# A change to a kernel

A Trainium2 kernel in Tile. Each change is traced through the code before it is run; then its result is given, and at the end why.

## The inputs

From the reference program:

~~~python
D_MODEL = 1024
BATCH = 1
SEQ = 1024
DEPTH = 1
D_MIX = D_MODEL
D_RWKV = D_MIX // 2
D_CONV = D_MIX - D_RWKV
HEAD_DIM = 64
N_RWKV_HEADS = D_RWKV // HEAD_DIM
N_CONV_GROUPS = D_CONV // HEAD_DIM
W_LORA = 32
A_LORA = 32
V_LORA = 32
G_LORA = 96
CONV_WIDTH = 31
FFN_CONV_WIDTH = 3
D_FF = 2816
GLU_COLS = 2 * D_CONV
RWKV_COLS = 3 * D_RWKV + W_LORA + A_LORA + G_LORA
COLS_FIRST = GLU_COLS + RWKV_COLS
COLS_REST = COLS_FIRST + V_LORA
RMS_EPS = 1e-6
LN_EPS = 1e-5
GN_EPS = 64e-5
kernel_name = "rwkv7_conformer_hymba_convffn_trunk"
_drawn_inputs = setup_inputs
def setup_inputs(seed: int = 0) -> dict:
    key = jax.random.key(seed)
    ks = iter(jax.random.split(key, 40))
    f32 = jnp.float32
    def nrm(shape, scale):
        return jax.random.normal(next(ks), shape, f32) * scale
    def unif(shape, lo, hi):
        return jax.random.uniform(next(ks), shape, f32, lo, hi)
    L, Lr = DEPTH, DEPTH - 1
    return {
        "x": nrm((BATCH, SEQ, D_MODEL), 1.0),
        "w_in_first": nrm((D_MODEL, COLS_FIRST), D_MODEL ** -0.5),
        "mu_first": unif((RWKV_COLS,), 0.0, 1.0),
        "w_in_rest": nrm((Lr, D_MODEL, COLS_REST), D_MODEL ** -0.5),
        "mu_rest": unif((Lr, RWKV_COLS + V_LORA), 0.0, 1.0),
        "vres_v0": nrm((Lr, D_RWKV), 0.5),
        "vres_up": nrm((Lr, V_LORA, D_RWKV), 0.1),
        "decay_w0": unif((L, D_RWKV), -6.0, 1.0),
        "decay_up": nrm((L, W_LORA, D_RWKV), 0.1),
        "iclr_a0": nrm((L, D_RWKV), 0.5),
        "iclr_up": nrm((L, A_LORA, D_RWKV), 0.1),
        "gate_up": nrm((L, G_LORA, D_RWKV), G_LORA ** -0.5),
        "k_k": 0.85 + nrm((L, D_RWKV), 0.05),
        "k_a": 1.0 + nrm((L, D_RWKV), 0.05),
        "r_k": nrm((L, N_RWKV_HEADS, HEAD_DIM), 0.1),
        "lnx_g": 1.0 + nrm((L, D_RWKV), 0.05),
        "lnx_b": nrm((L, D_RWKV), 0.01),
        "cconv_w": nrm((L, CONV_WIDTH, D_CONV), CONV_WIDTH ** -0.5),
        "cconv_b": nrm((L, D_CONV), 0.01),
        "cln_g": 1.0 + nrm((L, D_CONV), 0.05),
        "cln_b": nrm((L, D_CONV), 0.01),
        "w_out": nrm((L, D_MIX, D_MODEL), D_MIX ** -0.5),
        "norm_pre_mix": 1.0 + nrm((L, D_MODEL), 0.05),
        "norm_post_mix": 1.0 + nrm((L, D_MODEL), 0.05),
        "norm_pre_ffn": 1.0 + nrm((L, D_MODEL), 0.05),
        "norm_post_ffn": 1.0 + nrm((L, D_MODEL), 0.05),
        "ffn_up": nrm((L, D_MODEL, 2 * D_FF), D_MODEL ** -0.5),
        "ffn_conv_w": nrm((L, FFN_CONV_WIDTH, 2 * D_FF), FFN_CONV_WIDTH ** -0.5),
        "ffn_conv_b": nrm((L, 2 * D_FF), 0.01),
        "ffn_down": nrm((L, D_FF, D_MODEL), D_FF ** -0.5),
    }
def setup_inputs(seed=0):
    import zlib
    import numpy as np
    out = dict(_drawn_inputs(seed))
    spreads = {}
    factors = {'decay_up': 3.732, 'lnx_b': 8.0, 'cconv_b': 4.803, 'cln_b': 8.0, 'ffn_conv_b': 7.022}
    for name, (base, spread) in spreads.items():
        noise = np.random.default_rng([zlib.crc32(name.encode()), seed]).standard_normal(out[name].shape)
        drawn = base * np.exp(spread * noise) if base else spread * noise
        out[name] = __import__('jax').numpy.asarray(drawn.astype(out[name].dtype))
    for name, factor in factors.items():
        out[name] = (out[name] * factor).astype(out[name].dtype)
    return out
~~~

## The kernel

This version passes the check below. Parts that the changes do not touch are left out, as marked.

~~~python
import math
from contextlib import ExitStack, contextmanager
from itertools import islice
from types import SimpleNamespace
import numpy as np
import concourse.bacc as bacc
import concourse.bass as bass
import concourse.mybir as mybir
import concourse.tile as tile
from concourse.bass_utils import run_bass_kernel_spmd
F32 = mybir.dt.float32
F32R = mybir.dt.float32r
BF16 = mybir.dt.bfloat16
AF = mybir.ActivationFunctionType
ALU = mybir.AluOpType
AX = mybir.AxisListType
PSUM = bass.MemoryType.PSUM
DRAM = bass.MemoryType.DRAM
P = 128
SEQ = 1024
D = 1024
KT = D // P
HALF = 512
QUARTER = 256
CH = 64
NCH = QUARTER // CH
NH = 8
D_RWKV = 512
D_CONV = 512
W_LORA = 32
A_LORA = 32
G_LORA = 96
CONV_W = 31
D_FF = 2816
FT = D_FF // P
GLU = 2 * D_CONV
RMS_EPS = 1e-6
LN_EPS = 1e-5
GN_EPS = 64e-5
DECAY = math.exp(-0.5)
BUFS = {"v": 2, "gd": 1, "pt": 4, "kk": 1, "l8": 5, "ca": 6, "ck": 6, "r": 2,
        "bvg": 2, "mixr": 1, "co": 6, "c": 4, "t2": 2, "ct": 1}
EARLY, EVERY = 8, 3
PRIO = {"top": 500, "rwkv": 1000, "norm": 200000, "conv": 300000, "proj": 400000}
PARAMS = [
    ("mu_r", 4), ("mu_k", 4), ("mu_v", 4), ("mu_wa", 1), ("mu_g", 1),
    ("k_k", 4), ("k_a", 4), ("r_k", 4), ("lnx_g", 4), ("lnx_b", 4),
    ("w0", 4), ("a0", 4), ("cb", 4), ("cln_g", 4), ("cln_b", 4),
    ("pre_mix", 8), ("pre_ffn", 8), ("cw", 4 * CONV_W),
    ("fw", 3 * 2 * FT), ("fb", 2 * FT),
]
POFF = {}
_o = 0
for _n, _c in PARAMS:
    POFF[_n] = _o
    _o += _c
NPAR = _o
CONSTS = [("ident", 128), ("blk", 128), ("mask", 65), ("scan", 256)]
COFF = {}
_o = 0
for _n, _c in CONSTS:
    COFF[_n] = (_o, _o + _c)
    _o += _c
NCONST = _o
def constants():
    c = np.zeros((P, NCONST), np.float32)
    def put(name, v):
        c[:, COFF[name][0]:COFF[name][1]] = v
    i = np.arange(P)
    put("ident", np.eye(P))
    put("blk", (i[:, None] // 64) == (i[None, :] // 64))
    put("mask", (i[:, None] % CH) <= np.arange(-1, CH)[None, :])
    put("scan", (np.arange(QUARTER) % CH != 0)[None, :])
    return c
class Trunk:
    def __init__(self, ctx, tc, a):
        self.ctx, self.tc, self.nc, self.a = ctx, tc, tc.nc, a
        self.at = dict(PRIO)
        self.n = 0
    def nm(self, s):
        self.n += 1
        return f"{s}_{self.n}"
    @contextmanager
    def stream(self, name):
        old, self.tc.cur_priority = self.tc.cur_priority, self.at[name]
        yield
        self.at[name], self.tc.cur_priority = self.tc.cur_priority, old
    def bank(self, tag="pb"):
        return self.psum.tile([P, 512], F32, tag=tag, bufs=self.banks[tag], name=self.nm(tag))
    def tl(self, tag, shape, dt=F32):
        return self.mix.tile(shape, dt, tag=tag, bufs=BUFS[tag], name=self.nm(tag))
    def par(self, name, j, n=P):
        c = POFF[name] + j
        return self.params[:n, c:c + 1]
    def con(self, name):
        return self.const[:, COFF[name][0]:COFF[name][1]]
    def mm(self, out, lhsT, rhs, start=True, stop=True, skip=False):
        return self.nc.tensor.matmul(out, lhsT, rhs, start=start, stop=stop, skip_group_check=skip)
    def after(self, i, first):
        self.tc.add_manual_dep(
            i.ins, first.ins.name,
            mybir.DependencyInfo(mybir.DependencyClass.NoSync, mybir.DependencyReason.DATA),
            reason="the bank's first matmul clears it")
    def transpose(self, out, in_, n=P):
        self.nc.tensor.transpose(out, in_, self.con("ident")[:n, :n])
    def rstd(self, out, ssum, scale, eps, tag="var"):
        n = out.shape[1]
        v = self.small.tile([P, 8], F32, tag=tag, bufs=2, name=self.nm("var"))
        self.nc.vector.tensor_scalar(v[:, :n], ssum, scale, eps, ALU.mult, ALU.add)
        self.nc.gpsimd.tensor_tensor(out, v[:, :n], self.mhalf[:, :n], ALU.pow)
    def split(self, hi, lo, src, pool=False):
        eng = self.nc.gpsimd if pool else self.nc.vector
        return self.nc.scalar.copy(hi, src), eng.tensor_tensor(lo, src, hi.bitcast(F32), ALU.subtract)
    def weight(self, src, shape, held=False):
        with self.tc.high_priority():
            raw = self.wp.tile(shape, F32, tag="wr", bufs=3, name=self.nm("wr"))
            self.nc.sync.dma_start(raw, src)
            if held:
                hi, lo = (self.hp.tile(shape, F32R, tag="h", name=self.nm("w")) for _ in range(2))
            else:
                hi, lo = (self.wp.tile(shape, F32R, tag=t, bufs=2, name=self.nm(t)) for t in ("wh", "wl"))
            self.split(hi, lo, raw, True)
        return hi, lo
    def setup(self):
        nc, tc, ctx, a = self.nc, self.tc, self.ctx, self.a
        pool = lambda name, **kw: ctx.enter_context(tc.tile_pool(name=name, bufs=1, **kw))
        self.cp = pool("const")
        self.small = ctx.enter_context(tc.tile_pool(name="small", bufs=4))
        self.wp = ctx.enter_context(tc.tile_pool(name="wp", bufs=1))
        self.hp = ctx.enter_context(tc.tile_pool(name="hp", bufs=2 * KT))
        self.dp = pool("dram", space=DRAM)
        self.rowp = pool("rowp")
        cp = self.cp
        self.params = cp.tile([P, NPAR], F32, name="params")
        self.const = cp.tile([P, NCONST], F32, name="const")
        with tc.high_priority():
            nc.sync.dma_start(self.const[:, :P], a["consts"][:, :P])
        nc.sync.dma_start(self.params, a["params"])
        nc.sync.dma_start(self.const[:, P:], a["consts"][:, P:])
        self.mhalf = cp.tile([P, 8], F32, name="mhalf")
        nc.gpsimd.memset(self.mhalf, -0.5)
        self.mixd = self.dp.tile([SEQ, D], F32, name="mixd")
        self.x1d = self.dp.tile([SEQ, D], F32, name="x1d")
        self.ssq = cp.tile([P, 8, 4], F32, name="ssq")
        self.ecarry = cp.tile([P, 2, EARLY, 2], F32, name="ecarry")
    def setup_mixer(self, ctx):
        nc, tc, a = self.nc, self.tc, self.a
        pool = lambda name, bufs=1: ctx.enter_context(tc.tile_pool(name=name, bufs=bufs))
        cp = pool("mconst")
        self.mix = pool("mix")
        self.psum = ctx.enter_context(tc.tile_pool(name="psum", bufs=1, space=PSUM))
        self.banks = {"pb": 2, "pn": 1, "pe": 2}
        self.xs = [self.psum.tile([P, 512], F32, name=f"xs{g}") for g in range(2)]
        self.dw = cp.tile([P, 1024], F32, name="dw")
        self.Y = self.psum.tile([P, 512], F32, name="Y")
        self.lora = cp.tile([P, 2, D_RWKV], F32, name="lora")
        nc.sync.dma_start(self.lora, a["lora"])
        n = POFF["k_k"]
        self.omu = cp.tile([P, n], F32, name="omu")
        nc.vector.tensor_scalar(self.omu, self.params[:, :n], -1.0, 1.0, ALU.mult, ALU.add)
        ka = POFF["k_a"]
        self.hw0 = cp.tile([P, 8], F32, name="hw0")
        nc.vector.tensor_scalar(self.hw0, self.params[:, POFF["w0"]:POFF["w0"] + 8], 0.5, None, ALU.mult)
        self.ka = cp.tile([P, 8], F32, name="ka")
        ka = self.params[:, POFF["k_a"]:POFF["k_a"] + 4]
        nc.vector.tensor_scalar(self.ka[:, 0:4], ka, 0.5, None, ALU.mult)
        nc.vector.tensor_scalar(self.ka[:, 4:8], ka, -0.5, 1.0, ALU.mult, ALU.add)
        cw = self.params[:, POFF["cw"]:POFF["cw"] + 4 * CONV_W]
        nc.vector.tensor_scalar(cw, cw, 0.5, None, ALU.mult)
        self.carry = cp.tile([P, n], F32, name="carry")
        self.ccarry = cp.tile([P, 4, CONV_W - 1], F32, name="ccarry")
    def channels(self, rows, gname, hs, toks, tags=("pn",)):
        nc = self.nc
        n = len(rows) * P
        per = 512 // n
        for b, k0 in enumerate(range(0, KT, per)):
            ps = self.bank(tags[b % len(tags)])
            for i in range(per):
                k = k0 + i
                for t, row in enumerate(rows):
                    o = (k % 4) * P
                    self.transpose(ps[:, i * n + t * P:i * n + (t + 1) * P], row[k // 4][:, o:o + P])
            for i in range(per):
                g = self.par(gname, k0 + i)
                hi, lo = hs[k0 + i]
                pv = ps[:, i * n:(i + 1) * n]
                self.mark_hi = nc.scalar.activation(hi[:, toks], pv, AF.Copy, scale=g)
                self.mark_lo = nc.vector.scalar_tensor_tensor(lo[:, toks], pv, g, hi[:, toks].bitcast(F32), ALU.mult, ALU.subtract)
    def pairs(self, what):
        return [tuple(self.hp.tile([P, HALF], F32R, tag="h", name=self.nm(what)) for _ in range(2))
                for _ in range(KT)]
    def load_rows(self, h, rows):
        for t, row in enumerate(rows):
            rs = slice(h * HALF + t * P, h * HALF + (t + 1) * P)
            for j in range(2):
                self.nc.sync.dma_start(row[j], self.a["x"][rs, j * 512:(j + 1) * 512])
    def norm_rows(self, rows):
        nc = self.nc
        for t, row in enumerate(rows):
            ss = self.small.tile([P, 4], F32, tag="ss", name=self.nm("ss"))
            if t % 2:
                bs = self.small.tile([P, 4, 6], F32, tag="gn", bufs=3, name=self.nm("bs"))[:, 0:2]
                for j in range(2):
                    nc.vector.bn_stats(bs[:, j], row[j])
                nc.vector.bn_aggr(ss[:, 0:2], bs)
                nc.vector.scalar_tensor_tensor(ss[:, 2:3], ss[:, 0:1], ss[:, 0:1], ss[:, 1:2], ALU.mult, ALU.add)
            else:
                for j in range(2):
                    junk = self.tl("pt", [P, 512])
                    nc.scalar.activation(junk, row[j], AF.Square, accum_out=ss[:, j:j + 1])
                nc.vector.tensor_tensor(ss[:, 2:3], ss[:, 0:1], ss[:, 1:2], ALU.add)
            self.rstd(ss[:, 3:4], ss[:, 2:3], 1.0 if t % 2 else 1.0 / D, RMS_EPS)
            nc.scalar.activation(row[0], row[0], AF.Copy, scale=ss[:, 3:4])
            nc.vector.tensor_scalar(row[1], row[1], ss[:, 3:4], None, ALU.mult)
    def project(self, src, m, hs):
        ps = self.bank()
        for j in range(2):
            wh, wl = self.weight(src[j], [P, 4, m])
            for kk in range(4):
                hi, lo = hs[4 * j + kk]
                first, last = j == 0 and kk == 0, j == 1 and kk == 3
                self.mm(ps[:m], wh[:, kk], hi, start=first, stop=False)
                self.mm(ps[:m], wh[:, kk], lo, start=False, stop=False)
                self.mm(ps[:m], wl[:, kk], hi, start=False, stop=last)
        return ps
    def shift(self, ps, out, mu, h, n=P):
        nc = self.nc
        m = self.params[:n, mu:mu + 1]
        with self.tc.high_priority():
            nc.scalar.activation(out, ps[:n], AF.Copy, scale=self.omu[:n, mu:mu + 1])
            if h == 1:
                nc.vector.scalar_tensor_tensor(
                    out[:, 0:1], self.carry[:n, mu:mu + 1], m, out[:, 0:1], ALU.mult, ALU.add)
            else:
                nc.vector.tensor_copy(self.carry[:n, mu:mu + 1], ps[:n, HALF - 1:HALF])
            nc.vector.scalar_tensor_tensor(
                out[:, 1:], ps[:n, :HALF - 1], m, out[:, 1:], ALU.mult, ALU.add)
    def wa_in(self, h, hs, st):
        nc = self.nc
        ps = self.project(self.a["w_wa"], 64, hs)
        wa = self.dw[0:64, 0:HALF]
        self.shift(ps, wa, POFF["mu_wa"], h, 64)
        nc.scalar.activation(wa[:W_LORA], wa[:W_LORA], AF.Tanh)
        st["wa"] = wa
    def gate_in(self, h, hs, st):
        nc = self.nc
        ps = self.project(self.a["w_g"], G_LORA, hs)
        g = self.tl("gd", [G_LORA, HALF])
        self.shift(ps, g, POFF["mu_g"], h, G_LORA)
        nc.scalar.activation(g, g, AF.Tanh, scale=0.5)
        nc.vector.tensor_scalar(g, g, 0.5, 0.5, ALU.mult, ALU.add)
        st["g"] = g
    def rkv_in(self, h, hs, st, name):
        name, pp = name
        j = "rkv".index(name)
        if name == "v":
            t = self.tl("v", [P, 2, HALF])
        else:
            t = self.row("row", 4).rearrange("p (l t) -> p l t", l=2)
        for l in range(2):
            i = 4 * j + 2 * pp + l
            self.shift(self.project(self.a["w_in"][i], P, hs), t[:, l], POFF["mu_r"] + i, h)
        st[name, pp] = t
    def glu_in(self, h, hs, st, i):
        nc, a = self.nc, self.a
        ps2 = self.project(a["w_in"][16 + i], P, hs)
        c = self.tl("c", [P, CONV_W - 1 + HALF])
        with self.tc.high_priority():
            nc.scalar.activation(c[:, CONV_W - 1:], ps2, AF.Tanh, scale=0.5)
# ... lines 270 to 274 left out
        with self.tc.high_priority():
            nc.vector.scalar_tensor_tensor(c[:, CONV_W - 1:], c[:, CONV_W - 1:], 1.0, ps1, ALU.add, ALU.mult)
        if h == 0:
            nc.gpsimd.tensor_copy(self.ccarry[:, i], c[:, HALF:])
        st["c", i] = c
    def conv(self, st, i, pool=False):
        nc = self.nc
        c, co = st["c", i], self.tl("co", [P, HALF])
        st["co", i] = co
        w = lambda j: self.par("cw", i * CONV_W + j)
        nc.scalar.activation(co, c[:, :HALF], AF.Identity, scale=w(0), bias=self.par("cb", i))
        for j in range(1, CONV_W):
            if pool:
                t = self.tl("ct", [P, HALF])
                nc.scalar.activation(t, c[:, j:j + HALF], AF.Copy, scale=w(j))
                nc.gpsimd.tensor_tensor(co, co, t, ALU.add)
                continue
            nc.vector.scalar_tensor_tensor(co, c[:, j:j + HALF], w(j), co, ALU.mult, ALU.add)
    def conv_norm(self, st):
        nc = self.nc
        co = [st["co", i] for i in range(4)]
        for t in range(4):
            sl = slice(t * P, (t + 1) * P)
            ps = self.bank("pn")
            for i in range(4):
                self.transpose(ps[:, i * P:(i + 1) * P], co[i][:, sl])
            bs = self.small.tile([P, 6], F32, tag="cs", name=self.nm("bs"))
            nc.vector.bn_stats(bs, ps)
            mv = self.small.tile([P, 4], F32, tag="cs", name=self.nm("mv"))
            nc.vector.bn_aggr(mv[:, 0:2], bs)
            self.rstd(mv[:, 2:3], mv[:, 1:2], 1.0, LN_EPS, "cv")
            xn = self.tl("t2", [P, D_CONV])
            nc.vector.tensor_scalar(xn, ps, mv[:, 0:1], mv[:, 2:3], ALU.subtract, ALU.mult)
            ps = self.bank("pn")
            for i in range(4):
                self.transpose(ps[:, i * P:(i + 1) * P], xn[:, i * P:(i + 1) * P])
            for i in range(4):
                nc.scalar.activation(co[i][:, sl], ps[:, i * P:(i + 1) * P], AF.Silu,
                                     bias=self.par("cln_b", i), scale=self.par("cln_g", i))
    def elementwise(self, q, st):
        nc = self.nc
        off = (q % 2) * QUARTER
        tok = slice(off, off + QUARTER)
        w3 = lambda t: t.rearrange("p l (c t) -> p l c t", c=NCH)
        flat = lambda t: t.rearrange("p l t -> p (l t)")
        temp = lambda: self.tl("pt", [P, 2, QUARTER])
        halves = [slice(l * QUARTER, (l + 1) * QUARTER) for l in range(2)]
        w = SimpleNamespace(off=off, st=st, GD=[], bon=[], R=[], CA=[], CK=[], bv=[])
        w.GE = self.small.tile([P, NCH, NH], F32, tag="GE", bufs=2, name=self.nm("GE"))
        w.AR, w.BK = (self.tl("l8", [P, 4, NCH, 2, CH]) for _ in range(2))
        kk4 = self.tl("kk", [P, 4, QUARTER])
        for pp in range(2):
            k, kk = st["k", pp][:, :, tok], kk4[:, 2 * pp:2 * pp + 2]
            ss = self.bank("pe")
            for l in range(2):
                nc.scalar.activation(kk[:, l], k[:, l], AF.Square, scale=self.par("k_k", 2 * pp + l))
            self.mm(ss, self.con("blk"), flat(kk))
            nc.vector.tensor_scalar(flat(kk), ss, 1e-24, None, ALU.max)
        nc.scalar.activation(kk4, kk4, AF.Ln)
        nc.scalar.activation(kk4, kk4, AF.Exp, scale=-0.5)
        for pp in range(2):
            r, k = (st[n, pp][:, :, tok] for n in "rk")
            ar, bk = w.AR[:, 2 * pp:2 * pp + 2], w.BK[:, 2 * pp:2 * pp + 2]
            kk, sg, aa, e = kk4[:, 2 * pp:2 * pp + 2], temp(), temp(), temp()
            wf, av = self.bank("pe"), self.bank("pe")
            for l in range(2):
# ... lines 341 to 357 left out
            gd = self.small.tile([P, 2 * NCH], F32, tag="gd", bufs=4, name=self.nm("gd"))
# ... lines 359 to 377 left out
    def scores(self, w, j):
        nc = self.nc
        AR, BK = w.AR, w.BK
        if j == 0:
            w.L = self.tl("l8", [P, NCH * NH, CH])
        Lq = w.L
        mask = lambda o: self.con("mask")[:, o:o + CH].unsqueeze(1).broadcast_to([P, 4, CH])
        for c in (2 * j, 2 * j + 1):
            CA = self.tl("ca", [P, NH, CH])
# ... lines 387 to 397 left out
    def keys(self, w):
        nc = self.nc
        for pp in range(2):
            bv = w.BK[:, 2 * pp:2 * pp + 2].rearrange("p l c a t -> p (l c) (a t)")
            ge = w.GD[pp].unsqueeze(2).broadcast_to([P, 2 * NCH, 2 * CH])
            nc.vector.tensor_tensor(bv, bv, ge, ALU.mult)
        for c in range(NCH):
# ... lines 405 to 407 left out
            CK = self.tl("ck", [P, NH, CH])
            w.CK.append(CK)
            nc.scalar.copy(CK, ps.rearrange("p (h t) -> p h t", h=NH))
        w.RT = RT = self.tl("l8", [P, NCH * NH, CH])
        nc.gpsimd.memset(RT[32:64, :, 0:32], 0.0)
        rv = RT.rearrange("p (c q d) t -> p d q c t", c=NCH, q=4)
# ... lines 414 to 417 left out
    def bonus(self, w):
        nc = self.nc
        st, off = w.st, w.off
        for j in range(2):
            bo = self.bank("pe")
            b = self.tl("bvg", [P, 4, P])
            for pp in range(2):
                self.mm(bo[:, pp * 256:(pp + 1) * 256], self.con("blk"), w.bon[pp][:, :, j * P:(j + 1) * P])
# ... lines 426 to 430 left out
    def inverses(self, w):
# ... lines 432 to 439 left out
        for j in range(1, 31):
            n = 31 - j
            tmp = self.small.tile([P, 240], F32, tag="sub", bufs=1, name=self.nm("sub"))
            tv = tmp[64:128, :n * j].rearrange("p (i c) -> p i c", i=n)
            nc.vector.tensor_tensor(tv, dv[:, j + 1:, j:j + 1].broadcast_to([64, n, j]),
                                    dv[:, j:j + 1, :j].broadcast_to([64, n, j]), ALU.mult)
            nc.vector.tensor_tensor(dv[:, j + 1:, :j], dv[:, j + 1:, :j], tv, ALU.add)
    def merge(self, w):
        nc = self.nc
        Lq, Dq = w.L, self.dw.rearrange("p (i j) -> p i j", i=32)
        RT = w.RT
# ... lines 451 to 456 left out
        for c in range(NCH):
            tm = Dq[32:64, 16 + 8 * (c % 2):24 + 8 * (c % 2)]
            ps = self.xs[c % 2]
            us = slice(8 * c, 8 * c + 8)
            heads = lambda t: t.rearrange("p (u t) -> p u t", u=8)
            for u in range(8):
                g = 8 * c + u
# ... lines 464 to 472 left out
    def values(self, w, c):
        R = w.R[c]
        for g in range(2):
            ps = self.xs[g][0:64, 256:512]
            for l in range(2):
                self.transpose(ps[:, l * P:(l + 1) * P],
                               w.st["v", g][:, l, w.off + c * CH:w.off + (c + 1) * CH])
            self.nc.scalar.copy(R[0:64, 4 * g:4 * g + 4], ps.rearrange("p (h t) -> p h t", h=4))
    def recurrence(self, w, c, mixr, last):
        nc = self.nc
        Lq, RT, R, CA, CK, Y = w.L, w.RT, w.R[c], w.CA[c], w.CK[c], self.Y
        yr = slice(64 * (c % 2), 64 * (c % 2) + 64)
        heads = lambda t: t.rearrange("p (h t) -> p h t", t=CH)
        if not last:
            nxt = self.tl("r", [P, NH, CH])
            if c == NCH - 1:
                self.R = nxt
# ... lines 490 to 492 left out
        for g in range(2):
            hs = range(4 * g, 4 * g + 4)
            gs = slice(4 * g, 4 * g + 4)
            xs = self.xs[g]
            o = lambda h, b=0: slice(b + (h % 4) * CH, b + (h % 4 + 1) * CH)
            for h in hs:
                self.mm(xs[0:64, o(h)], Lq[:, c * NH + h], R[:, h])
# ... lines 500 to 506 left out
            XG = self.small.tile([P, 4, CH], F32, tag="XG", bufs=2, name=self.nm("XG"))
            nc.scalar.copy(XG[0:64], heads(xs[0:64, 0:256]))
            if not last:
                nc.gpsimd.tensor_tensor(XG[64:128], R[64:128, gs],
                                        w.GE[64:128, c, gs].unsqueeze(2).broadcast_to([64, 4, CH]), ALU.mult)
            for h in hs:
                self.mm(xs[64:128, o(h)], RT[0:64, c * NH + h], XG[0:64, h % 4])
            nc.scalar.copy(R[64:128, gs], heads(xs[64:128, 0:256]))
            if not last:
                for h in hs:
                    self.mm(xs[64:128, o(h, 256)], CK[:, h], R[:, h])
                nc.vector.tensor_tensor(nxt[64:128, gs], heads(xs[64:128, 256:512]), XG[64:128], ALU.add)
            for h in hs:
                self.mm(Y[yr, h * CH:(h + 1) * CH], CA[:, h], R[:, h], start=False, stop=True, skip=True)
        if c % 2:
            o = w.off + (c - 1) * CH
            nc.scalar.copy(mixr[:, :, o:o + P], Y.rearrange("p (a t) -> p a t", a=4))
    def finish(self, w, j, mixr):
        nc = self.nc
        ts = slice(w.off + j * P, w.off + (j + 1) * P)
        ms = mixr[:, :, ts]
        y = ms.rearrange("p a (b t) -> p a b t", b=2)
        y2 = self.bank("pe").rearrange("p (a b t) -> p a b t", a=4, b=2)
        s = self.small.tile([P, 3, 4, 2], F32, tag="gn", name=self.nm("gn"), bufs=3)
        bc = lambda t: t.unsqueeze(3).broadcast_to([P, 4, 2, CH])
        f8 = lambda t: t.rearrange("p a b -> p (a b)")
        nc.vector.tensor_reduce(s[:, 0], y, AX.X, ALU.add)
        nc.vector.tensor_scalar(s[:, 0], s[:, 0], -1.0 / CH, None, ALU.mult)
        nc.vector.tensor_tensor(y, y, bc(s[:, 0]), ALU.add)
        nc.scalar.activation(y2, y, AF.Square)
        nc.vector.tensor_reduce(s[:, 1], y2, AX.X, ALU.add)
        self.rstd(f8(s[:, 2]), f8(s[:, 1]), 1.0 / CH, GN_EPS, "gv")
        nc.vector.tensor_tensor(y, y, bc(s[:, 2]), ALU.mult)
        ps, gp = self.bank("pe"), self.bank("pe")
        for p in range(4):
            o = slice(p * P, (p + 1) * P)
            self.transpose(ps[:, o], ms[:, p])
        for p in range(4):
            o = slice(p * P, (p + 1) * P)
            self.mm(gp[:, o], self.lora[:G_LORA, 1, o], w.st["g"][:, ts])
        for p in range(4):
            nc.scalar.activation(ms[:, p], ps[:, p * P:(p + 1) * P], AF.Identity,
                                 bias=self.par("lnx_b", p), scale=self.par("lnx_g", p))
        nc.vector.tensor_tensor(ms, ms, w.bv[j], ALU.add)
        nc.vector.tensor_tensor(ms, ms, gp.rearrange("p (a t) -> p a t", a=4), ALU.mult)
    def w_out(self, h, mixr, co):
        nc = self.nc
        if h == 0:
            acts = self.pairs("m")
        else:
            acts = []
            for tags in (("l8", "l8"), ("l8", "l8")):
                two = [self.tl(n, [P, 4, HALF], F32R) for n in tags]
                acts += [tuple(b[:, k] for b in two) for k in range(4)]
        for k in range(KT):
            self.split(*acts[k], mixr[:, k] if k < 4 else co[k - 4])
        def evac(ch, pss):
            for b, ps in enumerate(pss):
                o = self.tl("t2", [P, 512])
                junk = self.small.tile([P, 256], BF16, tag="jk", bufs=1, name=self.nm("jk"))
                with self.tc.high_priority():
                    nc.vector.tensor_copy(o, ps)
                    for t in range(2):
                        tt = 4 * h + 2 * b + t
                        c = slice(t * 256, (t + 1) * 256)
                        nc.scalar.activation(junk, ps[:, c], AF.Square, accum_out=self.ssq[:, tt, ch:ch + 1])
                r = h * HALF + b * 256
                nc.sync.dma_start(
                    self.mixd[r:r + 256, ch * 256:(ch + 1) * 256].rearrange("(t p) c -> p t c", t=2),
                    o.rearrange("p (t c) -> p t c", t=2))
        for ch in range(4):
            pss = [self.bank(), self.bank()]
            first = [None, None]
            for k2 in range(KT // 2):
                wh, wl = self.weight(self.a["w_out"][ch, k2], [P, 2, 256])
                for t in range(4):
                    for kk in range(2):
                        k = 2 * k2 + kk
                        hi, lo = acts[k]
                        s = slice(t * P, (t + 1) * P)
                        out = pss[t // 2][:, (t % 2) * 256:(t % 2 + 1) * 256]
                        start = k == 0 and t % 2 == 0
                        i = self.mm(out, hi[:, s], wh[:, kk], start=start, stop=False, skip=True)
                        if start:
                            first = i
                        elif k == 0 and kk == 0:
                            self.after(i, first)
                        self.mm(out, hi[:, s], wl[:, kk], start=False, stop=False, skip=True)
                        self.mm(out, lo[:, s], wh[:, kk], start=False, stop=k == KT - 1, skip=True)
            evac(ch, pss)
    def setup_ffn(self, ctx):
        nc, tc = self.nc, self.tc
        pool = lambda name, bufs=1: ctx.enter_context(tc.tile_pool(name=name, bufs=bufs))
        cp = pool("fconst")
        self.psum = ctx.enter_context(tc.tile_pool(name="psum2", bufs=1, space=PSUM))
        self.banks = {"pb": 6, "pn": 2}
        self.nrowp = pool("nrowp")
        self.ap = pool("actp", 2 * FT)
        self.f2p = pool("f2p", 6)
        self.post_mix, self.post_ffn = (cp.tile([P, D], F32, name=n) for n in ("post_mix", "post_ffn"))
        nc.sync.dma_start(self.post_mix, self.a["post_mix"].broadcast_to([P, D]))
        nc.sync.dma_start(self.post_ffn, self.a["post_ffn"].broadcast_to([P, D]))
        self.fcarry = cp.tile([P, 2, FT, 2], F32, name="fcarry")
        self.fss = cp.tile([P, 8, 2], F32, name="fss")
    def row(self, tag, n):
        return (self.rowp if tag == "row" else self.nrowp).tile([P, D], F32, tag=tag, bufs=n, name=self.nm(tag))
    def norm_ffn(self, h, row, pieces, post, hs, ahead=2, tags=("pn",)):
        nc = self.nc
        rows = []
        def channels(tp):
            if not tp:
                hs.extend(self.pairs("f"))
            self.channels(rows[2 * tp:2 * tp + 2], "pre_ffn", hs, slice(tp * 256, (tp + 1) * 256), tags)
        for t in range(4):
            if t == ahead:
                channels(0)
            tt = 4 * h + t
            rs = slice(tt * P, (tt + 1) * P)
            m, xs = row(), pieces()
            nc.sync.dma_start(m, self.mixd[rs])
            cut = lambda c: slice(c * 512, (c + 1) * 512)
            for c, x in enumerate(xs):
                nc.sync.dma_start(x, self.a["x"][rs, cut(c)])
            s = self.small.tile([P, 4], F32, tag="ss", name=self.nm("ss"))
            nc.vector.tensor_reduce(s[:, 0:1], self.ssq[:, tt], AX.X, ALU.add)
            self.rstd(s[:, 1:2], s[:, 0:1], 1.0 / D, RMS_EPS)
            nc.vector.scalar_tensor_tensor(m, m, s[:, 1:2], post, ALU.mult, ALU.mult)
            for c, x in enumerate(xs):
                nc.vector.tensor_tensor(x, x, m[:, cut(c)], ALU.add)
                nc.sync.dma_start(self.x1d[rs, cut(c)], x)
                nc.scalar.activation(m[:, cut(c)], x, AF.Square, accum_out=s[:, 2 + c:3 + c])
            nc.vector.tensor_tensor(s[:, 2:3], s[:, 2:3], s[:, 3:4], ALU.add)
            self.rstd(s[:, 3:4], s[:, 2:3], 1.0 / D, RMS_EPS)
            nc.scalar.activation(m[:, cut(0)], xs[0], AF.Copy, scale=s[:, 3:4])
            nc.vector.tensor_scalar(m[:, cut(1)], xs[1], s[:, 3:4], None, ALU.mult)
            rows.append((m[:, :512], m[:, 512:]))
            yield
        channels(1)
    def ffn_pair(self, h, hs, i, temp, out=None):
        nc = self.nc
        accs = []
        for br in range(2):
            ch = br * FT + i
            ps = self.project(self.a["ffn_up"][ch], P, hs)
            acc = temp()
            carry = (self.ecarry if i < EARLY else self.fcarry)[:, br, i]
            w = lambda j: self.par("fw", j * 2 * FT + ch)
            with self.tc.high_priority():
                nc.scalar.activation(acc, ps, AF.Identity, scale=w(2), bias=self.par("fb", ch))
                if h == 0:
                    nc.scalar.copy(carry, ps[:, HALF - 2:])
                for j in (1, 0):
                    o = 2 - j
                    nc.vector.scalar_tensor_tensor(acc[:, o:], ps[:, :HALF - o], w(j), acc[:, o:], ALU.mult, ALU.add)
                    if h == 1:
                        nc.vector.scalar_tensor_tensor(acc[:, :o], carry[:, j:], w(j), acc[:, :o],
                                                       ALU.mult, ALU.add)
            accs.append(acc)
        nc.scalar.activation(accs[0], accs[0], AF.Gelu_apprx_tanh)
# ... lines 666 to 668 left out
    def act_pair(self, src):
        hi = self.ap.tile([P, HALF], F32R, tag="act", name=self.nm("ahi"))
        lo = self.ap.tile([P, HALF], F32R, tag="act", name=self.nm("alo"))
        return (hi, lo), self.split(hi, lo, src)
    def ffn_up(self, h, hs, side, every, early=()):
        temp = lambda: self.f2p.tile([P, HALF], F32, tag="f2", name=self.nm("acc"))
        acts = [self.act_pair(e)[0] for e in early]
        for i in range(len(early), FT):
            pair, marks = self.act_pair(self.ffn_pair(h, hs, i, temp))
            acts.append(pair)
            if (i - len(early)) % every == every - 1:
                with self.tc.issue_after(marks[0].ins), self.tc.issue_after(marks[1].ins):
                    next(side, None)
        return acts
    def ffn_out(self, tt, f, x, ps):
        nc = self.nc
        rs = slice(tt * P, (tt + 1) * P)
        cut = lambda c: slice(c * 512, (c + 1) * 512)
        s = self.small.tile([P, 2], F32, tag="ss", name=self.nm("ss"))
        nc.vector.tensor_tensor(s[:, 0:1], self.fss[:, tt, 0:1], self.fss[:, tt, 1:2], ALU.add)
        self.rstd(s[:, 1:2], s[:, 0:1], 1.0 / D, RMS_EPS)
        for c in (1, 0):
            cs = cut(c)
            nc.vector.scalar_tensor_tensor(f[:, cs], ps if c else f[:, cs], s[:, 1:2], self.post_ffn[:, cs],
                                           ALU.mult, ALU.mult)
        for c, eng in ((1, nc.vector), (0, nc.gpsimd)):
            cs = cut(c)
            eng.tensor_tensor(x[:, cs], x[:, cs], f[:, cs], ALU.add)
            nc.sync.dma_start(self.a["out"][rs, cs], x[:, cs])
    def ffn_down(self, h, acts, out):
        nc = self.nc
        rows = [None] * 4
        def evac(t, ch, ps):
            tt = 4 * h + t
            if ch == 0:
                rows[t] = self.row("row", 4), self.row("nrow", 4)
                nc.sync.dma_start(rows[t][1], self.x1d[tt * P:(tt + 1) * P])
            f, x = rows[t]
            junk = self.f2p.tile([P, 512], F32, tag="f2", name=self.nm("junk"))
            with self.tc.high_priority():
                nc.scalar.activation(junk, ps, AF.Square, accum_out=self.fss[:, tt, ch:ch + 1])
                if ch == 0:
                    nc.vector.tensor_copy(f[:, :512], ps)
                elif h:
                    out(tt, f, x, ps)
                else:
                    nc.vector.tensor_copy(f[:, 512:], ps)
                    out(tt, f, x, f[:, 512:])
        def mms(ps, k, t, wh, wl):
            hi, lo = acts[k]
            s = slice(t * P, (t + 1) * P)
            self.mm(ps, hi[:, s], wh, start=k == 0, stop=False)
            self.mm(ps, hi[:, s], wl, start=False, stop=False)
            self.mm(ps, lo[:, s], wh, start=False, stop=k == FT - 1)
        for ch in range(2):
            pss = [self.bank() for _ in range(4)]
            held = KT if h == 1 and ch == 1 else 0
            for k in range(FT - held):
                w = self.weight(self.a["ffn_down"][ch, k], [P, 512])
                for t in range(4):
                    mms(pss[t], k, t, *w)
            ws = [self.weight(self.a["ffn_down"][ch, k], [P, 512], True) for k in range(FT - held, FT)]
            for t in range(4):
                for i, w in enumerate(ws):
                    mms(pss[t], FT - held + i, t, *w)
                evac(t, ch, pss[t])
    def run(self):
        self.setup()
        sts = [{}, {}]
        with ExitStack() as ctx:
            self.setup_mixer(ctx)
            h0, early = self.mixer(sts)
        with ExitStack() as ctx:
            self.setup_ffn(ctx)
            h1 = []
            row = lambda: self.row("nrow", 4)
            norm = self.norm_ffn(1, row, lambda: (lambda t: (t[:, :512], t[:, 512:]))(row()), self.post_mix, h1, 3)
            acts = self.ffn_up(0, h0, islice(norm, 3), EVERY, early)
            list(norm)
            outs = []
            self.ffn_down(0, acts, lambda *a: outs.append(a))
            acts = self.ffn_up(1, h1, (self.ffn_out(*a) for a in outs), 2)
            self.ffn_down(1, acts, self.ffn_out)
    def mixer(self, sts):
        nc, tc = self.nc, self.tc
        W = [None] * 4
        mixes = [None] * 2
        def project(h, hs, names):
            with self.stream("proj"):
                for n in names.split():
                    if n == "w":
                        self.wa_in(h, hs, sts[h])
                    elif n == "g":
                        self.gate_in(h, hs, sts[h])
                    elif n[0] == "u":
                        self.glu_in(h, hs, sts[h], int(n[1]))
                    else:
                        self.rkv_in(h, hs, sts[h], (n[0], int(n[1])))
        def elementwise(q):
            with self.stream("rwkv"):
                W[q] = self.elementwise(q, sts[q // 2])
        def chunk(q, c):
            with self.stream("rwkv"):
                if c == 0:
                    W[q].R.append(self.R)
                self.values(W[q], c)
                self.recurrence(W[q], c, mixes[q // 2], q == 3 and c == NCH - 1)
        def step(fn, q, *args):
            if q < 4:
                with self.stream("rwkv"):
                    fn(W[q], *args)
        def prepare(q):
            c = lambda i: chunk(q - 1, i) if q else None
            f = lambda i: step(self.finish, q - 1, i, mixes[(q - 1) // 2]) if q else None
            c(0)
            step(self.scores, q, 0)
            step(self.scores, q, 1)
            c(1)
            step(self.inverses, q)
            c(2)
            f(0)
            c(3)
            step(self.keys, q)
            f(1)
            if q != 2:
                step(self.bonus, q)
        def conv(h, tiles, q=None, g=None):
            if q is None:
                with ExitStack() as gate, self.stream("conv"):
                    if g is not None:
                        gate.enter_context(self.tc.issue_after(W[g].mark.ins))
                    for i in tiles:
                        self.conv(sts[h], i, True)
                return
            with self.stream("conv"), self.tc.issue_after(W[q].mark.ins):
                for i in tiles:
                    self.conv(sts[h], i)
        def conv_norm(h):
            with self.stream("conv"):
                self.conv_norm(sts[h])
        def channels(rows, hs):
            with self.stream("norm"):
                self.channels(rows, "pre_mix", hs, slice(0, HALF), ("pn", "pb", "pb"))
        cut = lambda t: (t[:, :512], t[:, 512:])
        with self.stream("norm"):
            two = [self.tl("l8", [P, 2, D]) for _ in range(2)]
            rows = [cut(two[t // 2][:, t % 2]) for t in range(4)]
            with self.tc.high_priority():
                self.load_rows(0, rows)
            self.norm_rows(rows)
        hs = self.pairs("h")
        channels(rows, hs)
        self.R = self.tl("r", [P, NH, CH])
        nc.vector.memset(self.R[64:128], 0.0)
        project(0, hs, "k0 k1 w r0 r1")
        with self.stream("norm"):
            two = self.tl("mixr", [P, 2, D])
            rows = [cut(two[:, t]) for t in range(2)]
            rows += [tuple(self.tl(n, [P, 512]) for _ in range(2)) for n in ("ck", "co")]
            self.load_rows(1, rows)
            with tc.issue_after(self.mark_hi.ins), tc.issue_after(self.mark_lo.ins):
# ... lines 830 to 838 left out
        project(0, hs, "u2 u3")
        hs = self.pairs("h")
        channels(rows, hs)
        mixes[0] = self.tl("mixr", [P, 4, HALF])
        prepare(1)
        project(1, hs, "k0 k1 w r0 r1")
        step(self.merge, 1)
        elementwise(2)
        conv(0, (2, 3, ), 1)
        conv_norm(0)
        project(1, hs, "u0 u1 u2 u3")
        prepare(2)
        project(1, hs, "v0 v1 g")
        step(self.bonus, 2)
        step(self.merge, 2)
        elementwise(3)
        conv(1, (0,))
        conv(1, (1,), 2)
        with self.stream("proj"):
            self.w_out(0, mixes[0], [sts[0]["co", i] for i in range(4)])
        mixes[1] = self.tl("mixr", [P, 4, HALF])
        prepare(3)
        step(self.merge, 3)
        with self.stream("top"):
            post = self.tl("kk", [P, D])
            nc.sync.dma_start(post, self.a["post_mix"].broadcast_to([P, D]))
            h0 = []
            list(self.norm_ffn(0, lambda: self.row("row", 4), lambda: [self.tl("pt", [P, HALF]) for _ in range(2)], post, h0,
                               2, ("pn", "pb", "pb")))
        conv(1, (2,), None, 3)
        conv(1, (3,), None, 3)
        conv_norm(1)
        early = []
        with self.stream("proj"):
            for i in range(0, EARLY, 2):
                two = self.row("row", 4)
                for l in range(2):
                    early.append(self.ffn_pair(0, h0, i + l, lambda: self.tl("pt", [P, HALF]),
                                               two[:, l * HALF:(l + 1) * HALF]))
        prepare(4)
        with self.stream("proj"):
            self.w_out(1, mixes[1], [sts[1]["co", i] for i in range(4)])
        return h0, early
def pack(ins):
    f = lambda n: np.asarray(ins[n], np.float32)
    out = {}
    out["x"] = f("x").reshape(SEQ, D)
    w = f("w_in_first")
    def kmajor(cols):
        m = cols.shape[1]
        return np.ascontiguousarray(cols.reshape(2, 4, P, m).transpose(0, 2, 1, 3))
    q0 = GLU
# ... lines 891 to 900 left out
    def rows(m, nk):
        return np.ascontiguousarray(m.reshape(nk, P, 2, 512).transpose(2, 0, 1, 3))
# ... lines 903 to 908 left out
    def pad(v):
        r = np.zeros(P, np.float32)
        r[:v.size] = v
        return r
# ... lines 913 to 925 left out
    out["consts"] = constants()
    out["post_mix"] = f("norm_post_mix")
    out["post_ffn"] = f("norm_post_ffn")
    return out
def build(nc, arrays):
    a = {n: nc.dram_tensor(n, v.shape, F32, kind="ExternalInput").ap() for n, v in arrays.items()}
    a["out"] = nc.dram_tensor("out", (SEQ, D), F32, kind="ExternalOutput").ap()
    with tile.TileContext(nc, schedule_with_timeline_sim=True) as tc, ExitStack() as ctx:
        Trunk(ctx, tc, a).run()
def kernel(**inputs):
    arrays = pack(inputs)
    nc = bacc.Bacc("TRN2", target_bir_lowering=False, num_devices=1)
    build(nc, arrays)
    res = run_bass_kernel_spmd(nc, [arrays], core_ids=[0])
    return np.asarray(res.results[0]["out"]).reshape(np.shape(inputs["x"]))
~~~

## The check

Each version is built for the chip and then run in the instruction-level simulator with its race detector on. The run must end, and the outputs must be finite and agree with the reference within bounds. A version can fail by a data race, a semaphore race, a deadlock, NaN or inf, wrong values, a read of memory that it has not written, or a refusal by the build. The simulator fills memory that was never written with NaN and refuses most reads of bytes that still belong to an earlier tile. Tile gives a tile its slot at its first write; tiles of one tag take their slots in the order in which the code first writes them, while other ready work may be reordered; a deadlock over slots is found when the kernel is built. The race detector takes semaphore waits and drains, with what follows from them, as order. Queue order serves between TensorE's matmuls and transposes, except in the row-tile case below; on another engine it does not order a compute instruction's write after an earlier compute instruction's read, whatever the distance. It also counts as data races, when nothing orders them, two engines on one PSUM bank and 32-partition quadrant, reads included; two matmuls from different row tiles of one tiling mode into one bank and quadrant; and two Pool instructions in which different Q7 cores both read or both write the same 16 partitions, the cores being counted from each operand's start partition. A wait on an engine's compute instruction covers its earlier compute instructions. Most reads of SBUF or PSUM bytes last written under another tensor's name are refused, padding included.

## Change 1, to the kernel above

~~~diff
--- before.py
+++ after.py
@@ -137,6 +137,8 @@
             nc.sync.dma_start(self.const[:, :P], a["consts"][:, :P])
         nc.sync.dma_start(self.params, a["params"])
         nc.sync.dma_start(self.const[:, P:], a["consts"][:, P:])
+        self.post_mix = cp.tile([P, D], F32, name="post_mix")
+        nc.sync.dma_start(self.post_mix, self.a["post_mix"].broadcast_to([P, D]))
         self.mhalf = cp.tile([P, 8], F32, name="mhalf")
         nc.gpsimd.memset(self.mhalf, -0.5)
         self.mixd = self.dp.tile([SEQ, D], F32, name="mixd")
@@ -565,7 +567,9 @@
                 o = self.tl("t2", [P, 512])
                 junk = self.small.tile([P, 256], BF16, tag="jk", bufs=1, name=self.nm("jk"))
                 with self.tc.high_priority():
-                    nc.vector.tensor_copy(o, ps)
+                    nc.vector.tensor_tensor(
+                        o.rearrange("p (t c) -> p t c", t=2), ps.rearrange("p (t c) -> p t c", t=2),
+                        self.post_mix[:, ch * 256:(ch + 1) * 256].unsqueeze(1).broadcast_to([P, 2, 256]), ALU.mult)
                     for t in range(2):
                         tt = 4 * h + 2 * b + t
                         c = slice(t * 256, (t + 1) * 256)
@@ -603,14 +607,13 @@
         self.nrowp = pool("nrowp")
         self.ap = pool("actp", 2 * FT)
         self.f2p = pool("f2p", 6)
-        self.post_mix, self.post_ffn = (cp.tile([P, D], F32, name=n) for n in ("post_mix", "post_ffn"))
-        nc.sync.dma_start(self.post_mix, self.a["post_mix"].broadcast_to([P, D]))
+        self.post_ffn = cp.tile([P, D], F32, name="post_ffn")
         nc.sync.dma_start(self.post_ffn, self.a["post_ffn"].broadcast_to([P, D]))
         self.fcarry = cp.tile([P, 2, FT, 2], F32, name="fcarry")
         self.fss = cp.tile([P, 8, 2], F32, name="fss")
     def row(self, tag, n):
         return (self.rowp if tag == "row" else self.nrowp).tile([P, D], F32, tag=tag, bufs=n, name=self.nm(tag))
-    def norm_ffn(self, h, row, pieces, post, hs, ahead=2, tags=("pn",)):
+    def norm_ffn(self, h, row, pieces, hs, ahead=2, tags=("pn",)):
         nc = self.nc
         rows = []
         def channels(tp):
@@ -630,9 +633,8 @@
             s = self.small.tile([P, 4], F32, tag="ss", name=self.nm("ss"))
             nc.vector.tensor_reduce(s[:, 0:1], self.ssq[:, tt], AX.X, ALU.add)
             self.rstd(s[:, 1:2], s[:, 0:1], 1.0 / D, RMS_EPS)
-            nc.vector.scalar_tensor_tensor(m, m, s[:, 1:2], post, ALU.mult, ALU.mult)
             for c, x in enumerate(xs):
-                nc.vector.tensor_tensor(x, x, m[:, cut(c)], ALU.add)
+                nc.vector.scalar_tensor_tensor(x, m[:, cut(c)], s[:, 1:2], x, ALU.mult, ALU.add)
                 nc.sync.dma_start(self.x1d[rs, cut(c)], x)
                 nc.scalar.activation(m[:, cut(c)], x, AF.Square, accum_out=s[:, 2 + c:3 + c])
             nc.vector.tensor_tensor(s[:, 2:3], s[:, 2:3], s[:, 3:4], ALU.add)
@@ -742,7 +744,7 @@
             self.setup_ffn(ctx)
             h1 = []
             row = lambda: self.row("nrow", 4)
-            norm = self.norm_ffn(1, row, lambda: (lambda t: (t[:, :512], t[:, 512:]))(row()), self.post_mix, h1, 3)
+            norm = self.norm_ffn(1, row, lambda: (lambda t: (t[:, :512], t[:, 512:]))(row()), h1, 3)
             acts = self.ffn_up(0, h0, islice(norm, 3), EVERY, early)
             list(norm)
             outs = []
@@ -860,10 +862,8 @@
         prepare(3)
         step(self.merge, 3)
         with self.stream("top"):
-            post = self.tl("kk", [P, D])
-            nc.sync.dma_start(post, self.a["post_mix"].broadcast_to([P, D]))
             h0 = []
-            list(self.norm_ffn(0, lambda: self.row("row", 4), lambda: [self.tl("pt", [P, HALF]) for _ in range(2)], post, h0,
+            list(self.norm_ffn(0, lambda: self.row("row", 4), lambda: [self.tl("pt", [P, HALF]) for _ in range(2)], h0,
                                2, ("pn", "pb", "pb")))
         conv(1, (2,), None, 3)
         conv(1, (3,), None, 3)
~~~

### Trace

**1. Hunks in order.**
- `setup`: new `self.post_mix`, [P, D] F32, pool `const` (bufs=1), filled by a broadcast DMA on sync.
- `w_out.evac`: `tensor_copy(o, ps)` becomes a Vector multiply of a `pb` bank by a slice of `post_mix`, into tag `t2`.
- `setup_ffn`: `post_mix` leaves pool `fconst`; `post_ffn` stays.
- `norm_ffn`: argument `post` goes; the product over `m` goes; the add becomes `scalar_tensor_tensor(x, m, s, x, mult, add)`.
- `run`: the call loses `self.post_mix`.
- `mixer`: the tile `post` (tag `kk`) and its DMA go.

**2. Who writes `post_mix` before the first read?** The DMA in `setup` writes all 1024 columns on 128 partitions, from `a["post_mix"]`. That array is built in `pack` as `f("norm_post_mix")`, shape (1, 1024), and `broadcast_to([P, D])` was already used on it. The first reader is `evac` of `w_out(0, ...)`, slices `ch*256:(ch+1)*256` for ch 0..3, which cover 0..1023. The tile is read under the name it was written with, and Tile derives the wait on the DMA. Closed.

**3. Is the new Vector multiply legal?** `o` and `ps` are [128, 512], viewed as [128, 2, 256]. The third operand is [128, 256], unsqueezed to [128, 1, 256] and broadcast to [128, 2, 256]. Shapes agree. Only one tensor input is in PSUM, which respects the Trainium skill's PSUM page (a second PSUM input would be read as zeros). Output is fp32 in SBUF, and the start partition is 0 everywhere. Legal.

**4. Column order.** For the bank of b, columns 0..255 are token tile 2b and columns 256..511 are tile 2b+1, both with model columns `ch*256..ch*256+255`. The same 256 gains applied to both halves is right for ch = 0, for ch = 2 (512..767) and for ch = 3 (768..1023). The store to `mixd` is unchanged.

**5. Is the sum of squares now taken of scaled data?** The line is still `nc.scalar.activation(junk, ps[:, c], AF.Square, accum_out=self.ssq...)`, and `ps` is not overwritten. The RMS therefore stays that of the unscaled product. Vector and Scalar both read this bank, as before; Tile serializes same-bank pairs of two engines, so the bank conflict is held off.

**6. Algebra in `norm_ffn`.** Before: x + (m·rstd)·post. After: x + (m·post)·rstd, with m·post coming from `mixd`. This is equal up to rounding. In `scalar_tensor_tensor(x, m[:, cut(c)], s[:, 1:2], x, ...)` the in-place operand is elementwise at equal offsets, and all operands are in SBUF starting at partition 0. The Square then overwrites `m[:, cut(c)]` after that read, a Scalar write behind a Vector read that Tile guards. For c = 1 the other half of `m` is untouched until its own read. Values hold.

**7. Waits that went with the removed blocks.** `post` was the last user of the single `kk` slot, after the elementwise work of q = 3. No later `kk` tile is printed, so no later tile of that tag waited on it. Both calls of `norm_ffn` drop the argument and the signature matches: `(h, row, pieces, hs, ahead, tags)` gets `h0, 2, (...)` and `h1, 3`.

**8. Space during the mixer.** Pool `const` is live together with all mixer pools, so does the extra 4096 bytes per partition fit? `kk` does not shrink, because `kk4` is [P, 4, 256] F32 = 4096 bytes. Bytes per partition, padded to 32:
- `const`, before: params 370·4 = 1480 → 1504; const 577·4 = 2308 → 2336; mhalf 32; ssq 128; ecarry 128. Sum 4128.
- `small`: var, cv, gv 2·32 each = 192; ss 4·32 = 128; gn 3·96 = 288; cs 4·32 = 128; GE 2·128 = 256; gd 4·32 = 128; sub 960; XG 2·1024 = 2048; jk 512. Sum 4640.
- `wp`: 3·2048 + 4·2048 = 14336.
- `hp`: 16·2048 = 32768.
- `rowp`: 4·4096 = 16384.
- `mconst`: dw 4096, lora 4096, omu 64, hw0 32, ka 32, carry 64, ccarry 480. Sum 8864.

**9. Pool `mix`.** v 8192, gd 2048, pt 8192, kk 4096, l8 5·8192 = 40960, ca 12288, ck 12288, r 4096, bvg 4096, mixr 8192, co 12288, c 4·2176 = 8704 (542 floats = 2168, padded), t2 4096, ct 2048. Sum 131584.

**10. Total.** 4128 + 4640 = 8768; + 14336 = 23104; + 32768 = 55872; + 16384 = 72256; + 8864 = 81120; + 131584 = 212704. The Trainium skill's SBUF page gives 224 KiB active less 16 KiB of descriptor scratch, about 208 KiB, that is 212992 bytes. The passing version leaves 288 bytes, consistent with that limit. With the new tile the sum is 216800, which is 3808 bytes over. Left-out lines could only add tags, not lower this sum.

**11. Can anything give the bytes back?** `fconst` loses 4096, but that pool is opened only in `setup_ffn`, after the mixer's ExitStack has closed. The FFN phase is thus neutral: +4096 in `const`, −4096 in `fconst`. In the mixer phase the removed `post` only borrowed the `kk` slot, whose size is fixed by `kk4`. No entry of `BUFS` changes. The overflow stands.

**12. Left-out lines.** Parts of `elementwise`, `mixer`, `ffn_pair` and others are not printed; the printed tiles alone already exceed the limit.

**13. Weighing.** The arithmetic, operands and ordering of the change close in steps 2 to 7. What remains is a permanent 4 KiB tile in a phase with 288 bytes to spare. That is met at build time on every schedule, ahead of any run. The forecast is that pool allocation for the mixer finds no SBUF space and the build refuses the kernel; the remaining doubt is the exact usable size.

Verdict before the run: the build refuses it (chance of passing: 5 in 100).

### Result

The version was refused by the build.

~~~text
ValueError: Not enough space for pool "mix" with 128.5 kb per partition, max_allocated=0 in MemoryType.SB. There was 124.625 kb per partition left
  Pool allocated at kernel.py:150
  line 938, in kernel: build(nc, arrays)
  line 933, in build: with tile.TileContext(nc, schedule_with_timeline_sim=True) as tc, ExitStack() as ctx:
~~~

## Trying a fix

Steps 8 to 11 found this fault. Pool "mix" asks 128.5 kb, step 9's 131584 bytes; 124.625 kb remain, so 3968 bytes are missing, where step 10 estimated 3808. The single `kk` slot, idle after `elementwise(3)`, can hold the gains through both `w_out` calls.

~~~diff
--- before.py
+++ after.py
@@ -138,6 +138,4 @@
         nc.sync.dma_start(self.params, a["params"])
         nc.sync.dma_start(self.const[:, P:], a["consts"][:, P:])
-        self.post_mix = cp.tile([P, D], F32, name="post_mix")
-        nc.sync.dma_start(self.post_mix, self.a["post_mix"].broadcast_to([P, D]))
         self.mhalf = cp.tile([P, 8], F32, name="mhalf")
         nc.gpsimd.memset(self.mhalf, -0.5)
@@ -858,4 +856,6 @@
         conv(1, (1,), 2)
         with self.stream("proj"):
+            self.post_mix = self.tl("kk", [P, D])
+            nc.sync.dma_start(self.post_mix, self.a["post_mix"].broadcast_to([P, D]))
             self.w_out(0, mixes[0], [sts[0]["co", i] for i in range(4)])
         mixes[1] = self.tl("mixr", [P, 4, HALF])
~~~

Without the `const` tile, 128.625 kb remain for the 128.5 kb of `mix`, and `kk` keeps its 4096 bytes. The DMA follows `kk4` of `elementwise(3)` in code order, and both `evac` uses follow the DMA. The risk is a slot deadlock if left-out lines keep `kk4` alive into `prepare(3)`; even then the splits of `w_out(0)` free `mixes[0]` without waiting for the gains. No FFN code reads the tile. A pass is likely. Chance of passing: 88 in 100.

The patched version passed the check.

The run confirms that the mixer's pools fit again and that no slot deadlock follows; the patched version was not run on a chip. It cures the fault and keeps the multiply in `evac`, giving up only the gains' early load in `setup`. The forecast's "both `evac` uses" miscounts: each `w_out` calls `evac` four times. That `kk` is "idle after `elementwise(3)`" rests partly on left-out lines, and the pass does not prove it.

## Why change 1 failed

The deciding rule is that the pools open together must fit in a partition's usable bytes; the message states the refusal, and the Trainium skill's SBUF page gives the size. Before the change, the mixer's `post` borrowed a slot that `kk4` had already paid for, and the FFN's own copy lay in `fconst`, opened after the mixer's pools had closed.

On a chip. The build refuses this version, so no program exists and nothing reaches a chip.

The trace in hindsight. The forecast was right, and for the right cause. Steps 8 to 11 decided it; step 9's sum equals the message's size for `mix` exactly.

Step 10 is false in "leaves 288 bytes": the message implies 128. It is also false in "3808 bytes over": the shortfall is 3968. Step 13 repeats "288 bytes to spare". The printed tiles before `mix` do recount to 81120, or 85216 with the new one. The 160 bytes missing against a limit of 212992 lie in left-out lines or in the usable size; nothing printed tells which. Step 10's remark that left-out lines could only add tags kept the conclusion safe.

The result settles the doubt in step 13 about whether the usable size would save the version. The patched version turns the borrowed slot of steps 7 and 11 into the cure.

To carry over. When a change moves a constant from a borrowed slot or a later pool into one that is live during the fullest phase, add up that phase's pools in bytes, and count a removed tile as a saving only if its tag's slots in that phase shrink, become fewer or disappear.
